# A change to a kernel

A Trainium2 kernel in raw Bass. Each change is traced through the code before it is run; then its result is given, and at the end why.

## The inputs

From the reference program:

~~~python
D_MODEL = 1024
BATCH = 1
SEQ = 1024
DEPTH = 2
NUM_MIXERS = 3
HEAD_DIM = 128
D_INNER = 2 * D_MODEL
MEM_HEADS = 4
MEM_LEN = 256
MIX_HEADS = D_INNER // HEAD_DIM - MEM_HEADS
A_KV_HEADS = MIX_HEADS // 3
A_GROUP = MIX_HEADS // A_KV_HEADS
A_WINDOW = 128
B_GROUPS = ((128, 1), (512, 4), (2048, 16))
NA_ROWS = 8
NA_COLS = 16
GRID_W = 64
ROPE_THETA = 500000.0
ROPE_DIMS = HEAD_DIM // 4
LN_EPS = 1e-5
ALPHA = (2 * DEPTH) ** 0.25
BETA = (8 * DEPTH) ** -0.25
NEG_INF = -1e30
N_A = len(range(0, DEPTH, NUM_MIXERS))
N_B = len(range(1, DEPTH, NUM_MIXERS))
N_C = len(range(2, DEPTH, NUM_MIXERS))
SPLIT_A = (MIX_HEADS * HEAD_DIM, A_KV_HEADS * HEAD_DIM, A_KV_HEADS * HEAD_DIM, MEM_HEADS * HEAD_DIM, D_INNER)
SPLIT_B = (len(B_GROUPS) * MIX_HEADS * HEAD_DIM, MIX_HEADS * HEAD_DIM, MIX_HEADS * HEAD_DIM, MEM_HEADS * HEAD_DIM, D_INNER)
SPLIT_C = (MIX_HEADS * HEAD_DIM, MIX_HEADS * HEAD_DIM, MIX_HEADS * HEAD_DIM, MEM_HEADS * HEAD_DIM, D_INNER)
def setup_inputs(seed: int = 0) -> dict:
    key = jax.random.key(seed)
    ks = jax.random.split(key, 12)
    nrm = jax.random.normal
    f32 = jnp.float32
    x = nrm(ks[0], (BATCH, SEQ, D_MODEL), f32)
    mem = nrm(ks[1], (BATCH, MEM_LEN, D_MODEL), f32)
    w_in_a = nrm(ks[2], (N_A, D_MODEL, sum(SPLIT_A)), f32) * D_MODEL ** -0.5
    sink_a = nrm(ks[3], (N_A, MIX_HEADS), f32)
    w_in_b = nrm(ks[4], (N_B, D_MODEL, sum(SPLIT_B)), f32) * D_MODEL ** -0.5
    w_in_c = nrm(ks[5], (N_C, D_MODEL, sum(SPLIT_C)), f32) * D_MODEL ** -0.5
    rpb_c = nrm(ks[6], (N_C, MIX_HEADS, 2 * NA_ROWS - 1, 2 * NA_COLS - 1), f32) * 0.1
    w_mkv = nrm(ks[7], (DEPTH, D_MODEL, 2 * MEM_HEADS * HEAD_DIM), f32) * D_MODEL ** -0.5
    w_out = nrm(ks[8], (DEPTH, D_INNER, D_MODEL), f32) * (D_INNER ** -0.5 * BETA)
    ln_g = 1.0 + 0.05 * nrm(ks[9], (DEPTH, D_MODEL), f32)
    ln_b = 0.02 * nrm(ks[10], (DEPTH, D_MODEL), f32)
    return {"x": x, "mem": mem, "w_in_a": w_in_a, "sink_a": sink_a, "w_in_b": w_in_b,
            "w_in_c": w_in_c, "rpb_c": rpb_c, "w_mkv": w_mkv, "w_out": w_out,
            "ln_g": ln_g, "ln_b": ln_b}
def setup_inputs(seed=0):
    import zlib
    import numpy as np
    out = dict(_drawn_inputs(seed))
    spreads = {}
    factors = {'mem': 3.847, 'sink_a': 8.0, 'w_mkv': 3.595}
    for name, (base, spread) in spreads.items():
        noise = np.random.default_rng([zlib.crc32(name.encode()), seed]).standard_normal(out[name].shape)
        drawn = base * np.exp(spread * noise) if base else spread * noise
        out[name] = __import__('jax').numpy.asarray(drawn.astype(out[name].dtype))
    for name, factor in factors.items():
        out[name] = (out[name] * factor).astype(out[name].dtype)
    return out
~~~

## The kernel

This version passes the check below. Parts that the changes do not touch are left out, as marked.

~~~python
from contextlib import ExitStack
import numpy as np
import concourse.bass as bass
from concourse import mybir
F32 = mybir.dt.float32
F32R = mybir.dt.float32r
ALU = mybir.AluOpType
ACT = mybir.ActivationFunctionType
P = 128
D = 1024
L = 1024
MEM = 256
# ... lines 13 to 17 left out
D_INNER = 2 * D
DEPTH = 2
# ... lines 20 to 25 left out
KH = 4
HALF = 512
TILES = L // P
NE = D_INNER // P
# ... lines 30 to 41 left out
PRODUCTS = 7
STEPS = 4 * PRODUCTS
PAIRS = (20, 40)
FIRST_PAIR = (0, 20)
TAIL = 14
MKV_STAGES = 4 * DEPTH * MEM_HEADS
OUT_STAGES = 4 * NE
LAYER_STAGE = (MKV_STAGES, MKV_STAGES + PRODUCTS * PAIRS[0] + OUT_STAGES)
OUT_STAGE = (LAYER_STAGE[0] + PRODUCTS * PAIRS[0], LAYER_STAGE[1] + PRODUCTS * PAIRS[1])
STAGES = OUT_STAGE[1] + OUT_STAGES
LAYER_LOAD = (MKV_STAGES, MKV_STAGES + 4 * PAIRS[0] + OUT_STAGES)
# ... lines 53 to 58 stand in the diff
X_OPS = 7
BANKS_X = 4
def layer_of(g):
    return 0 if g < PAIRS[0] else 1
def stage_of(g, j):
    layer = layer_of(g)
    return LAYER_STAGE[layer] + PRODUCTS * (g - FIRST_PAIR[layer]) + j
def load_of(g, m):
    layer = layer_of(g)
    return LAYER_LOAD[layer] + 4 * (g - FIRST_PAIR[layer]) + m
# ... lines 69 to 71 left out
    for layer in range(DEPTH):
# ... lines 73 to 80 left out
class Dest:
# ... lines 82 to 85 left out
    def pieces(self, h):
        first = h * HALF
# ... lines 88 to 110 left out
class Job:
# ... lines 112 to 117 left out
        self.number = 0
        halves = [t // 4 for t in order]
        self.first_half = halves[0]
        self.done = {max(n for n in range(TILES) if halves[n] == h): h for h in range(2)}
        self.free = []
    def bank(self, h):
        return 0 if h == self.first_half else 1
def dilated(v, d):
    return v.rearrange("p (n r) -> p r n", r=d)
def encoder(nc, x, mem, w_in_a, sink_a, w_in_b, w_mkv, w_out, ln_g, ln_b,
            rope_cos, rope_sin, mask_a, mask_b, mask_w, mask_b2, identity, out):
    ctx = ExitStack()
    with ctx:
        def sb(name, shape, dt=F32):
            return ctx.enter_context(nc.sbuf_tensor(name, shape, dt))
        def sem(name):
            return ctx.enter_context(nc.semaphore(name))
        XW = 2 * KH * HALF
# ... lines 136 to 143 stand in the diff
        trig = sb("trig", [P, 2, L])
        cosb, sinb = trig[0:ROPE, 0], trig[0:ROPE, 1]
        soft_in = trig[64:64 + BLOCKS, 0, 0:384].rearrange("p (a g m) -> p a g m", a=2, g=3)
# ... lines 147 to 190 left out
        b_o0 = [at(9216, L), at(10240, L)]
        b_o = [None, at(11264, L), at(12288, L)]
        b_gate = at(13312, L)
# ... lines 194 to 200 stand in the diff
        soft_dram = nc.dram_tensor("soft_scratch", [2, 3 * TILES, P], F32, kind="Internal").ap()
        weight_dram = nc.dram_tensor("weight_scratch", [3, L], F32, kind="Internal").ap()
        x1_dram = nc.dram_tensor("x1_scratch", [TILES, P, D], F32, kind="Internal").ap()
        mem_dram = nc.dram_tensor("mem_scratch", [DEPTH * MEM_HEADS, P, 2 * MEM], F32,
# ... lines 205 to 219 left out
        w_hi = sem("w_hi")
        w_lo = sem("w_lo")
# ... lines 222 to 272 left out
        y_hi = sem("y_hi")
        y_lo = sem("y_lo")
        br_ready = sem("br_ready")
        z_free = sem("z_free")
# ... lines 277 to 344 left out
        for layer in range(DEPTH):
# ... lines 346 to 361 left out
        def a_tiles(q, k):
            tiles = []
            for t in range(TILES):
                lo, hi = max(t - 1, 0), min(t + 2, TILES)
# ... lines 366 to 373 left out
        def b_tiles(g):
            q, tiles = b_q[g], []
            kd = b_k.rearrange("p (r n) -> p r n", r=4)
            if g == 0:
# ... lines 378 to 380 left out
                ends = b_k.rearrange("p (r t n) -> p r t n", r=4, t=TILES)[:, :, 0:TILES:TILES - 1, :]
# ... lines 382 to 401 left out
        def add_outcome(layer, number, o, gate, gate_pair, e, t1, t0, t_store, name, head=None):
# ... lines 403 to 410 left out
        for u in range(KV):
# ... lines 412 to 421 left out
            first = step_at(0, 4 * u + 2, 0)
# ... lines 423 to 493 left out
        for layer in range(DEPTH):
# ... lines 495 to 505 left out
        for layer in range(DEPTH):
# ... lines 507 to 535 left out
        def products(layer):
            return STEPS * PAIRS[layer]
        def s_view(layer, b, n, sink=False):
# ... lines 539 to 541 left out
        def p_view(layer, b, n, sink=False):
# ... lines 543 to 565 left out
        def pair_product(n):
            for layer in range(DEPTH):
                j = n - LAYER_STAGE[layer]
                if 0 <= j < PRODUCTS * PAIRS[layer]:
                    return FIRST_PAIR[layer] + j // PRODUCTS, j % PRODUCTS
            return None
        X_GROUPS = 4 * X_OPS
        def x_number(layer, j, i):
            return 4 + layer * X_GROUPS + 4 * j + i
        def x_source(j, i):
            first, second = slice(0, HALF), slice(HALF, D)
# ... lines 577 to 583 stand in the diff
                engine.wait_ge(row_in[n], 16)
            elif t < TILES - VECTOR_ROWS:
                engine.wait_ge(ln_done, t + 1)
            else:
                engine.wait_ge(ln_done_v, t - (TILES - VECTOR_ROWS) + 1)
        def y_tile_number(layer, h, e):
            return layer * 2 * NE + h * NE + e
        block = ctx.enter_context(nc.Block())
        def finished(n):
            ends = [OUT_STAGE[layer] + 2 * NE * (h + 1) - 1 for layer in range(DEPTH) for h in range(2)]
            if n in ends:
                return br_ready, 8 * (ends.index(n) + 1)
# ... lines 596 to 601 stand in the diff
        @block.sync
        def _(sp):
            nc.sync.dma_start(ident[:, :], identity).then_inc(const_in, 16)
# ... lines 605 to 623 left out
            def load_piece(load):
                slot = load % RAW
                if load >= RAW:
                    sp.wait_ge(w_lo, last_stage(load - RAW) + 1)
                dst, src = raw[:, slot], weight_piece(load)
                if src.ndim == 3:
                    dst = dst.rearrange("p (k n) -> p k n", k=KH)
                nc.sync.dma_start(dst, src).then_inc(raw_in[slot], 16)
# ... lines 632 to 638 left out
            def store_mem(head):
                sp.wait_ge(mv_free, head + 1)
# ... lines 641 to 646 left out
            for n in range(1, MKV_STAGES):
                loads_after(n + AHEAD)
                if n == 4:
                    for dst, src in ((cosb, rope_cos), (sinb, rope_sin), (m_a, mask_a)):
                        nc.sync.dma_start(dst, src).then_inc(const_in, 16)
# ... lines 652 to 656 left out
            def load_memory(layer, i, dst):
                nc.sync.dma_start(dst, mem_dram[layer * MEM_HEADS + i]).then_inc(mem_kv_in[i], 16)
            def store_outputs(layer, T):
                for number, o, _, _, _, _, t_store, name, _ in outcomes[layer]:
                    if t_store == T:
                        sp.wait_ge(y_done, y_ready(layer, number))
                        nc.sync.dma_start(y_dram[number], o).then_inc(stored[name], 16)
            def memory_a(T):
                if T == step_at(0, 14, 0):
                    for b in range(2):
                        sp.wait_ge(mkv_out[b], 8 * DEPTH * MEM_HEADS)
                    load_memory(0, 0, a_kv[0])
                    load_memory(0, 1, a_kv[1])
                for i, when in ((0, step_at(0, 17, 26)), (1, step_at(0, 18, 14))):
                    if T == when:
                        sp.wait_ge(pv_done, tile_count(jobs[0][HEADS + i], TILES - 1) + 1)
# ... lines 673 to 690 left out
            def values(T):
                for i in range(HEADS):
                    if T == step_at(1, 3 * i + 2, 8):
                        sp.wait_ge(t_free, values_filled(i))
                        if i > 0:
                            sp.wait_ge(rows_4_in, 32 * i)
                            sp.wait_ge(rows_16_in, 32 * i)
# ... lines 698 to 700 left out
                    if T == step_at(1, 3 * i + 2, 14):
                        sp.wait_ge(values_out, 16 * (i + 1))
                        if i > 0:
                            sp.wait_ge(pv_done, tile_count(jobs[1][3 * i - 1], TILES - 1) + 1)
# ... lines 705 to 712 left out
            def exchange(T):
                for i in range(HEADS):
                    s = T - step_at(1, 3 * i + 5, 0)
                    if s == 0:
                        stat = x_no[1, stat_time(i), "stat"]
                        sp.wait_ge(t_free, stat + 1)
                        for src, dst in soft_places(soft_rows_of(i)):
                            nc.sync.dma_start(dst, src).then_inc(soft_out, 16)
                        sp.wait_ge(soft_out, 16 * PLACES * (i + 1))
                        for g, d in enumerate(DIL):
                            for a in range(2):
                                src = soft_dram[a, g * TILES:(g + 1) * TILES, :
# ... lines 725 to 729 left out
                    if s == 16:
                        sp.wait_ge(comb, 11 * (i + 1))
                        nc.sync.dma_start(weight_dram.rearrange("g (b m) -> b g m", b=BLOCKS),
                                          weight).then_inc(weight_out, 16)
                    if s == 18:
                        sp.wait_ge(weight_out, 16 * (i + 1))
                        if i < HEADS - 1:
                            sp.wait_ge(t_free, values_filled(i + 1))
                        else:
                            sp.wait_ge(pv_done, tile_count(jobs[1][3 * HEADS], TILES - 1) + 1)
                        load_weights(0)
                    if s == 29:
                        sp.wait_ge(mixed, 10 * i + 3)
# ... lines 743 to 746 left out
            def memory_b(T):
                if T == step_at(1, 3, 2):
                    sp.wait_ge(c22_done, FIRST_PAIR[1] + 3)
                    sp.wait_ge(c21_done, FIRST_PAIR[1] + 3)
                    nc.sync.dma_start(mq_dram, b_gate).then_inc(spilled, 16)
                if T == step_at(1, 37, 4):
                    sp.wait_ge(pv_done, tile_count(jobs[1][3 * HEADS - 3], TILES - 1) + 1)
                    sp.wait_ge(values_out, 16 * HEADS)
                    sp.wait_ge(spilled, 16)
                    nc.sync.dma_start(b_vbuf[0], mq_dram).then_inc(mq_in, 16)
                if T == step_at(1, 36, 14):
                    sp.wait_ge(y_done, y_ready(1, HEADS - 2))
                    load_memory(1, 0, kv_b[0])
                if T == step_at(1, 37, 2):
                    sp.wait_ge(pv_done, tile_count(jobs[1][3 * HEADS - 2], TILES - 1) + 1)
# ... lines 762 to 765 left out
            def run(layer):
                for T in steps(layer):
                    if layer == 1:
                        values(T)
                        exchange(T)
                        memory_b(T)
# ... lines 772 to 779 stand in the diff
                        loads_after(LAYER_STAGE[layer] + T // 4 + AHEAD)
            def load_y_of(layer):
                def load_y(h, e):
                    n = y_tile_number(layer, h, e)
                    if h * NE + e >= 2:
                        sp.wait_ge(y_lo, n - 1)
                    if h == 0:
                        sp.wait_ge(*store_done[layer, e])
                    nc.sync.dma_start(y_raw[:, e % 2, :], y_dram[e, :, h * HALF:(h + 1) * HALF]
                                      ).then_inc(y_full[e % 2], 16)
                return load_y
            def out_projection(layer, residual, dst):
                load_y = load_y_of(layer)
                for h in range(2):
                    for e in range(NE):
                        n = OUT_STAGE[layer] + 2 * (h * NE + e)
                        loads_after(n + AHEAD)
                        if h == 0 and e == 4:
                            for name in stored:
                                if stores_after[layer][name]:
                                    sp.wait_ge(stored[name], 16 * stores_after[layer][name])
                            if layer == 1:
                                sp.wait_ge(rows_out, 16 * TILES)
# ... lines 803 to 808 left out
                        if h == 0 and e == 13:
                            nc.sync.dma_start(b_row, ln_b[layer].partition_broadcast(P)
                                              ).then_inc(gb_in, 16)
                            if layer == 0:
                                for m, src in ((m_b, mask_b), (m_w, mask_w), (m_b2, mask_b2)):
                                    nc.sync.dma_start(m, src).then_inc(mask_in, 16)
# ... lines 815 to 818 left out
                for t in range(TILES - VECTOR_ROWS):
                    sp.wait_ge(ln_done, layer * (TILES - VECTOR_ROWS) + t + 1)
                    nc.sync.dma_start(dst[t], rows[:, t, :]).then_inc(rows_out, 16)
                for t in range(TILES - VECTOR_ROWS, TILES):
                    sp.wait_ge(ln_done_v, layer * VECTOR_ROWS + t - (TILES - VECTOR_ROWS) + 1)
                    nc.sync.dma_start(dst[t], rows[:, t, :]).then_inc(rows_out, 16)
# ... lines 825 to 829 left out
            sp.wait_ge(rows_out, 16 * TILES * DEPTH)
        @block.gpsimd
        def _(pool):
# ... lines 833 to 843 left out
            def norms(layer):
                for h in range(2):
                    for t in range(4 * h, 4 * h + 4):
                        n = layer * TILES + t
                        pool.wait_ge(ln_aggr, n + 1)
                        nc.gpsimd.tensor_tensor(rstd[:, t, 0:1], mv[:, t, 1:2], power[:, 0:1],
                                                ALU.add).then_inc(ln_eps, 1)
# ... lines 851 to 861 left out
                    for t in range(4 * h, 4 * h + 4 - (VECTOR_ROWS if h == 1 else 0)):
                        pool.wait_ge(ln_scaled, layer * TILES + t + 1)
                        nc.gpsimd.tensor_tensor(rows[:, t, :], rows[:, t, :], b_row,
                                                ALU.add).then_inc(ln_done, 1)
# ... lines 866 to 871 left out
        def _(pe):
            def rows_to_columns(number, source, ready=None):
                if ready is not None:
                    pe.wait_ge(*ready)
# ... lines 876 to 882 stand in the diff
                n = 4 * layer + i + 1
                if j in (0, 5):
                    wait_rows(pe, layer, i)
                    ready = None
                elif j == 3:
                    wait_rows(pe, layer, 4 + i)
                    ready = None
# ... lines 890 to 896 stand in the diff
                w_l = ring[:, n % RING, 1, k * P:(k + 1) * P]
                nc.tensor.matmul(dst, w_h, x_h, start=start, stop=False, skip_group_check=again)
                nc.tensor.matmul(dst, w_h, x_l, start=False, stop=False, skip_group_check=again)
                return nc.tensor.matmul(dst, w_l, x_h, start=False, stop=stop,
                                        skip_group_check=again)
            def product_begins(g, j):
                layer = layer_of(g)
                first = g == FIRST_PAIR[layer]
                pe.wait_ge(w_lo, stage_of(g, j) + 1)
                if first:
                    pe.wait_ge(xt_lo, x_number(layer, j, 3) + 1)
# ... lines 908 to 915 stand in the diff
                    pe.wait_ge(c21_done, g)
                if j >= 2:
                    pe.wait_ge((r1_done, r5_done, r2_done, c12_done, c22_done)[j - 2], g + 1)
            def product_step(g, j, k):
                dst = PB[(g + (j in (1, 3, 5))) % 2][:, :]
                mm = three_parts(dst, stage_of(g, j), k, xs[:, j, 0, k, :], xs[:, j, 1, k, :],
                                 start=(k == 0 and j in (0, 1, 5)),
                                 stop=(k == KH - 1), again=True)
                if k == KH - 1:
                    mm.then_inc(prod, 1)
            def fill(layer, T):
# ... lines 927 to 932 left out
                for c, source in enumerate(sources):
                    mm = nc.tensor.transpose(TB[x_n % 2][:, c * P:(c + 1) * P], source, ident[:, :])
                mm.then_inc(t_ready, 1)
# ... lines 936 to 944 left out
            def transposes(layer, job, n):
# ... lines 946 to 954 left out
                for c, (_, k0) in enumerate(chunks):
                    mm = nc.tensor.transpose(TB[x_n % 2][:, c * P:(c + 1) * P], p[:, k0:k0 + P],
                                             ident[:, :])
                mm.then_inc(t_ready, 1)
            def outputs(layer, job, n):
                t, count = job.order[n], tile_count(job, n)
                if n == 0 and job.number > 0:
                    pe.wait_ge(o_free, 2 * job.number)
# ... lines 963 to 965 left out
                dst = OB[job.bank(t // 4)][:, (t % 4) * P:(t % 4 + 1) * P]
                chunks = job.tiles[t][4]
                for c, (v, _) in enumerate(chunks):
                    mm = nc.tensor.matmul(dst, job.values(v), pT[layer][count % 2][:, c * P:(c + 1) * P],
                                          start=(c == 0), stop=(c == len(chunks) - 1))
                mm.then_inc(pv_done, 1)
            def statistics(T):
                x_n = x_no[1, T, "stat"]
                pe.wait_ge(exp_done, tile_count(jobs[1][3 * stats_at[T] + 2], TILES - 1) + 1)
                pe.wait_ge(t_free, x_n - 1)
                for a in range(2):
                    mm = nc.tensor.transpose(TB[x_n % 2][0:3 * TILES, a * P:(a + 1) * P],
                                             soft[:, a, 0:3, :].rearrange("p g t -> p (g t)"),
                                             ident[:, :])
                mm.then_inc(t_ready, 1)
# ... lines 981 to 1005 left out
            def memory_projection():
# ... lines 1007 to 1010 left out
                for n in range(MKV_STAGES):
                    block, half = n // 2, n % 2
                    head, kv = block // 2, block % 2
                    pe.wait_ge(w_lo, n + 1)
                    if half == 0 and block >= 2:
                        pe.wait_ge(mk_free, block - 1)
                    for k in range(KH):
                        mm = three_parts(PB[kv][:, 0:MEM], n, k, mem_cols[:, 0, half * KH + k, :],
                                         mem_cols[:, 1, half * KH + k, :],
                                         start=(half == 0 and k == 0), stop=(half == 1 and k == 3))
                    mm.then_inc(prod, 1)
                    if n % 4 == 2:
# ... lines 1023 to 1025 left out
                        for f in range(2):
                            mm = nc.tensor.transpose(SB[head % 2][:, f * P:(f + 1) * P],
                                                     mem_vT[head % 2][:, f * P:(f + 1) * P],
                                                     ident[:, :])
                        mm.then_inc(mv_ready, 1)
                    if 4 <= n < 28:
                        x_group(0, (n - 4) // 4, n % 4)
            def out_projection(layer):
# ... lines 1034 to 1037 left out
                copied_out = [(s_free, tiles), (s_free, tiles), (freed[0], g + 1),
                              (t_free, transposed), (t_free, transposed),
                              (o_free, 2 * (jobs[layer][-1].number + 1)),
                              (o_free, 2 * (jobs[layer][-1].number + 1)), (freed[1], g + 1)]
                base = OUT_STAGE[layer]
                def is_split(h, e):
                    pe.wait_ge(w_lo, base + 2 * (h * NE + e) + 2)
                    pe.wait_ge(y_lo, y_tile_number(layer, h, e) + 1)
                def add_to(h, e, b, first=False, last=False, ends=False):
                    t, c = b // 2, b % 2
                    n = base + 2 * (h * NE + e) + c
                    if first:
                        if h == 0:
# ... lines 1051 to 1086 stand in the diff
            out_projection(0)
            run(1)
            out_projection(1)
        @block.scalar
        def _(act):
# ... lines 1092 to 1103 stand in the diff
            def evicted(dst, src, factor):
                if factor == 1.0:
                    return nc.scalar.copy(dst, src)
                return nc.scalar.mul(dst, src, factor)
            def first_part(g, h, j, done):
                dest = pairs[g].dests[0]
                if h == 0 and g == 0:
                    for b in range(2):
                        act.wait_ge(mkv_out[b], 8 * DEPTH * MEM_HEADS)
                if h == 0 and g == FIRST_PAIR[1]:
                    act.wait_ge(ln_done, TILES - VECTOR_ROWS)
                    act.wait_ge(ln_done_v, VECTOR_ROWS)
                act.wait_ge(*product_done(g, j))
# ... lines 1117 to 1119 left out
            def fifth_part(layer, g):
# ... lines 1121 to 1128 left out
                act.wait_ge(*product_done(g, 1))
                evicted(r5, PB[1 - g % 2][:, :], pairs[g].dests[1].factor).then_inc(r5_done, 1)
            def last_part(g):
# ... lines 1132 to 1134 left out
                act.wait_ge(*product_done(g, 6))
# ... lines 1136 to 1138 left out
            def fill(layer, T):
                _, sources, vbuf, first = fills[layer][T]
                x_n = x_no[layer, T, "fill"]
                act.wait_ge(t_ready, x_n + 1)
                nc.scalar.copy(vbuf[:, first:first + HALF], TB[x_n % 2][:, :]).then_inc(t_free, 1)
# ... lines 1144 to 1149 left out
            def statistics(T):
                i, x_n = stats_at[T], x_no[1, T, "stat"]
                if i < HEADS - 1:
                    act.wait_ge(c22_done, FIRST_PAIR[1] + 3 * i + 5)
                else:
                    act.wait_ge(rope_done, len(rope_no))
                act.wait_ge(t_ready, x_n + 1)
                nc.scalar.copy(soft_rows_of(i).rearrange("p a n -> p (a n)"),
                               TB[x_n % 2][0:3 * TILES, 0:2 * P]).then_inc(t_free, 1)
# ... lines 1159 to 1190 left out
            def keys_in_runs(i):
                act.wait_ge(*ready(FIRST_PAIR[1] + 3 * i + 1, 0, 0))
                nc.scalar.copy(b_k16.rearrange("p (a b m) -> p a b m", a=4, b=4),
# ... lines 1194 to 1201 left out
                nc.scalar.activation(r5, pairs[g].dests[e].buf[:, h * HALF:(h + 1) * HALF], ACT.Tanh,
                                     scale=0.5).then_inc(tanh_done, 1)
            def exponentials(i):
# ... lines 1205 to 1217 stand in the diff
                    if pair is not None:
                        first_part(pair.g, 0, 0, r1_done)
                    pair = pair_at(layer, T, 8)
                    if pair is not None:
                        fifth_part(layer, pair.g)
                    pair = pair_at(layer, T, 12)
                    if pair is not None:
                        first_part(pair.g, 1, 2, r2_done)
                    pair = pair_at(layer, T, STEPS)
                    if pair is not None:
                        last_part(pair.g)
                    if T < STEPS and T % 4 == 0:
                        for op in X_BEFORE[layer][T // 4]:
# ... lines 1231 to 1257 left out
            def memory_projection():
# ... lines 1259 to 1263 left out
                for n in range(MKV_STAGES):
# ... lines 1265 to 1269 left out
                    if n % 4 == 1:
                        act.wait_ge(*finished(n))
                        nc.scalar.copy(mem_vT[head % 2], PB[0][:, 0:MEM]).then_inc(mk_free, 1)
                    if n % 4 == 3:
# ... lines 1274 to 1276 left out
                        act.wait_ge(*finished(n))
                        nc.scalar.copy(mem_out[head % 2][:, 0:MEM], PB[1][:, 0:MEM]
                                       ).then_inc(mk_free, 1)
                        nc.scalar.copy(mem_out[head % 2][:, MEM:2 * MEM], SB[head % 2][:, 0:MEM]
                                       ).then_inc(mv_free, 1)
            def out_projection(layer):
                for q in range(2 * NE):
                    n = OUT_STAGE[layer] + 2 * q
                    if n + AHEAD < STAGES:
                        split_hi(n + AHEAD)
                    if q + 1 < 2 * NE:
                        y_tile(layer, q + 1)
# ... lines 1289 to 1298 stand in the diff
            run(1)
            out_projection(1)
        @block.vector
        def _(dve):
            def two(dst, a, b, op):
                return nc.vector.scalar_tensor_tensor(out=dst, in0=a, scalar=1.0, in1=b,
                                                      op0=ALU.mult, op1=op)
# ... lines 1306 to 1313 stand in the diff
                if due is not None and due[1] == 1:
                    second_sum(due[0])
            def quarter(g, m):
# ... lines 1317 to 1319 left out
            def first_sum(g):
                if g > 0:
                    dve.wait_ge(w_lo, stage_of(g - 1, 2) + 1)
                two(sums[:, 0], quarter(g, 0), quarter(g, 1), ALU.add).then_inc(s1_done, 1)
            def second_sum(g):
                dve.wait_ge(w_lo, stage_of(g, 1) + 1)
                two(sums[:, 0], sums[:, 0], quarter(g, 2), ALU.subtract).then_inc(s2_done, 1)
            def third_sum(g):
                dve.wait_ge(s1_done, g + 1)
                two(raw[:, load_of(g, 0) % RAW], quarter(g, 2), quarter(g, 0), ALU.subtract).then_inc(s3_done, 1)
            def fourth_sum(g):
                if g > 0:
                    dve.wait_ge(w_lo, stage_of(g - 1, 3) + 1)
                dve.wait_ge(s2_done, g + 1)
# ... lines 1334 to 1340 stand in the diff
                columns_lo(x_number(layer, j, i), xs[:, j, 1, :, cols], xs[:, j, 0, :, cols])
            def token_sums(layer, i):
                wait_rows(dve, layer, i)
                wait_rows(dve, layer, 4 + i)
                two(t1_rows[:, i, :], rows[:, 4 + i, 0:HALF], rows[:, i, 0:HALF], ALU.subtract).then_inc(t1_done, 1)
            def second_token_sums(layer, i):
                dve.wait_ge(t1_done, 4 * layer + i + 1)
                two(t2_rows[:, i, :], rows[:, 4 + i, HALF:D], t1_rows[:, i, :], ALU.subtract).then_inc(t2_done, 1)
            def third_token_sums(layer, i):
                two(t3_rows[:, i, :], rows[:, 4 + i, HALF:D], rows[:, 4 + i, 0:HALF], ALU.subtract
# ... lines 1351 to 1356 left out
            def summed(g, e, h, j, bank_, before, done):
                dest = pairs[g].dests[e]
                dve.wait_ge(*product_done(g, j))
                dve.wait_ge(before, g + 1)
# ... lines 1361 to 1385 left out
            def turn_ends(key):
# ... lines 1387 to 1389 left out
                for (view, _), (b, _) in zip(dest.views(h, ROPE), turned_views(dest, h)):
                    add = two(view, view, b, ALU.add)
                add.then_inc(rope_done, 1)
# ... lines 1393 to 1398 left out
            def sink_columns(job):
                if job.number:
                    dve.wait_ge(exp_done, TILES * job.number)
# ... lines 1402 to 1446 left out
            def weights_end(i):
# ... lines 1448 to 1454 left out
                nc.vector.tensor_tensor(w_sum, w_sum, z_tok[:, 2, :], ALU.add).then_inc(comb, 1)
# ... lines 1456 to 1461 left out
            def mix(i, h, part):
                cols, n = slice(h * HALF, (h + 1) * HALF), 10 * i + 5 * h
                o = [o[:, cols] for o in (b_o0[i % 2], b_o[1], b_o[2])]
                if part < 3:
                    if part == 0:
                        dve.wait_ge(weight_in, 16 * (2 * i + h + 1))
                        dve.wait_ge(o_free, 2 * jobs[1][3 * i + 2].number + 2)
                    two(o[part], o[part], wT[:, part, :], ALU.mult).then_inc(mixed, 1)
                elif part == 3:
                    dve.wait_ge(mixed, n + 2)
                    two(o[0], o[0], o[1], ALU.add).then_inc(mixed, 1)
                else:
                    dve.wait_ge(mixed, n + 4)
                    two(o[0], o[0], o[2], ALU.add).then_inc(mixed, 1)
            def output(layer, T):
                number, h = y_at[layer][T]
                _, o, gate, g, e, _, _, _, head = outcomes[layer][number]
                cols = slice(h * HALF, (h + 1) * HALF)
                dve.wait_ge(gate_done, gate_no[g, e, h] + 1)
                if head is not None:
                    dve.wait_ge(mixed, 10 * head + 5 * h + 5)
                    two(o[:, cols], o[:, cols], gate[:, cols], ALU.mult).then_inc(y_done, 1)
                    return
                job = jobs[layer][number if layer == 0 else number + 2 * HEADS]
                dve.wait_ge(o_free, 2 * job.number + 2)
                nc.vector.scalar_tensor_tensor(out=o[:, cols], in0=o[:, cols], scalar=0.5,
# ... lines 1488 to 1496 stand in the diff
                    pair = pair_at(layer, T, 16)
                    if pair is not None:
                        summed(pair.g, 0, 1, 3, PB[1 - pair.g % 2], r2_done, c12_done)
                    pair = pair_at(layer, T, 20)
                    if pair is not None:
                        if pair.g == FIRST_PAIR[1]:
                            dve.wait_ge(rows_out, 16 * TILES)
                        if pair.g == FIRST_PAIR[1] + 5:
                            dve.wait_ge(spilled, 16)
                        summed(pair.g, 1, 1, 4, PB[pair.g % 2], r5_done, c22_done)
                    pair = pair_at(layer, T, 24)
# ... lines 1508 to 1523 stand in the diff
                    for when, weight_sum in ((3, first_sum), (15, third_sum)):
                        pair = pair_at(layer, T, when)
                        if pair is not None and pair.g + 1 < FIRST_PAIR[layer] + PAIRS[layer]:
                            weight_sum(pair.g + 1)
                    for job in jobs[layer]:
                        if job.sink is not None and job.start == T:
                            sink_columns(job)
                    due = tile_at(layer, T, LAG_MASK)
                    if due is not None:
                        mask(layer, *due)
                    due = tile_at(layer, T, LAG_NORM)
                    if due is not None and due[0].whole:
# ... lines 1536 to 1583 left out
            def out_projection(layer):
# ... lines 1585 to 1592 left out
                def add(h, b):
                    t, cols = 4 * h + b // 2, slice((b % 2) * HALF, (b % 2 + 1) * HALF)
                    if b % 2 == 0:
                        dve.wait_ge(res_in[t], 16 * (layer + 1))
                    dve.wait_ge(br_ready, layer * 16 + h * 8 + b + 1)
                    nc.vector.scalar_tensor_tensor(out=rows[:, t, cols], in0=rows[:, t, cols],
                                                   scalar=ALPHA, in1=BB[b][:, :],
                                                   op0=ALU.mult, op1=ALU.add).then_inc(z_free, 1)
                def statistics(t):
                    n = layer * TILES + t
                    dve.wait_ge(z_free, 2 * n + 2)
                    for k in range(2):
                        nc.vector.bn_stats(stats[:, t, k, :], rows[:, t, k * HALF:(k + 1) * HALF]
                                           ).then_inc(ln_stat, 1)
                    dve.wait_ge(ln_stat, 2 * n + 2)
                    nc.vector.bn_aggr(mv[:, t, :], stats[:, t, :, :].rearrange("p a b -> p (a b)")
                                      ).then_inc(ln_aggr, 1)
                def norm(t):
                    h, m = t // 4, layer * 4 + t % 4 + 1
                    if h == 0:
                        dve.wait_ge(ln_rstd, layer * TILES + t + 1)
                        nc.vector.tensor_scalar(rows[:, t, :], rows[:, t, :], mv[:, t, 0:1],
                                                rstd[:, t, 1:2], ALU.subtract, ALU.mult
                                                ).then_inc(ln_normal[0], 1)
                    dve.wait_ge(ln_normal[h], m)
                    dve.wait_ge(gb_in, 32 * (layer + 1))
                    two(rows[:, t, :], rows[:, t, :], g_row, ALU.mult).then_inc(ln_scaled, 1)
# ... lines 1620 to 1655 stand in the diff
            run(1)
            out_projection(1)
def shape_constants():
# ... lines 1659 to 1692 left out
~~~

## The check

Each version is built for the chip and then run in the instruction-level simulator with its race detector on. The run must end, and the outputs must be finite and agree with the reference within bounds. A version can fail by a data race, a semaphore race, a deadlock, NaN or inf, wrong values, a read of memory that it has not written, or a refusal by the build. The simulator fills memory that was never written with NaN and refuses most reads of bytes that still belong to an earlier tile. The race detector takes semaphore waits and drains, with what follows from them, as order. Queue order serves between TensorE's matmuls and transposes, except in the row-tile case below; on another engine it does not order a compute instruction's write after an earlier compute instruction's read, whatever the distance. It also counts as data races, when nothing orders them, two engines on one PSUM bank and 32-partition quadrant, reads included; two matmuls from different row tiles of one tiling mode into one bank and quadrant; and two Pool instructions in which different Q7 cores both read or both write the same 16 partitions, the cores being counted from each operand's start partition. A wait on an engine's compute instruction covers its earlier compute instructions. Most reads of SBUF or PSUM bytes last written under another tensor's name are refused, padding included.

## Change 1, to the kernel above

~~~diff
--- before.py
+++ after.py
@@ -53,6 +53,7 @@
 OUT_LOAD = (LAYER_LOAD[0] + 4 * PAIRS[0], LAYER_LOAD[1] + 4 * PAIRS[1])
 LOADS = OUT_LOAD[1] + OUT_STAGES
 RAW, RING, AHEAD = 6, 4, 3
+LATE = 4
 LAG_MASK, LAG_EXP, LAG_NORM, LAG_T, LAG_PV, LAG_OUT = 1, 2, 3, 5, 7, 8
 VECTOR_ROWS = 4
 BRANCH_BANKS = (2, 3, 0, 4, 5, 6, 7, 1)
@@ -136,8 +137,11 @@
         x_ops = sb("x_ops", [P, X_OPS * XW], F32R)
         xs = x_ops.rearrange("p (j a k n) -> p j a k n", j=X_OPS, a=2, k=KH)
         mem_cols = x_ops[:, 6 * XW:7 * XW].rearrange("p (a k n) -> p a k n", a=2, k=2 * KH)
-        y_split = x_ops[:, 2 * XW:2 * XW + 2048].rearrange("p (s a n) -> p s a n", s=2, a=2)
-        y_raw = x_ops[:, 2 * XW + 2048:2 * XW + 3072].bitcast(F32).rearrange("p (s n) -> p s n", s=2)
+        Y_SLOTS = 2 + LATE
+        y_split = x_ops[:, 2 * XW:2 * XW + 1024 * Y_SLOTS].rearrange("p (s a n) -> p s a n",
+                                                                     s=Y_SLOTS, a=2)
+        y_raw = x_ops[:, 4 * XW - 1024:4 * XW].bitcast(F32).rearrange("p (s n) -> p s n", s=2)
+        late = x_ops[:, 4 * XW:4 * XW + 2048 * LATE].rearrange("p (s a n) -> p s a n", s=2 * LATE, a=2)
         raw = sb("raw", [P, RAW, HALF])
         sums = sb("sums", [P, 2, HALF])
         ring = sb("ring", [P, RING, 2, HALF], F32R)
@@ -194,7 +198,7 @@
         b_s = [at(16384 + 256 * b, 256) for b in range(3)]
         bank = [ctx.enter_context(nc.psum_tensor(f"bank{i}", [P, HALF], F32)) for i in range(8)]
         PB, SB, TB, OB = bank[0:2], bank[2:4], bank[4:6], bank[6:8]
-        XB = bank[4:8]
+        XB = (bank[4:8], bank[2:6])
         BB = [bank[b] for b in BRANCH_BANKS]
         v_dram = nc.dram_tensor("v_scratch", [L, DH], F32, kind="Internal").ap()
         y_dram = nc.dram_tensor("y_scratch", [NE, P, L], F32, kind="Internal").ap()
@@ -577,7 +581,7 @@
             return (rows[:, i, first], t1_rows[:, i, :], t2_rows[:, i, :], rows[:, 4 + i, second],
                     t3_rows[:, i, :], rows[:, i, second], t1_rows[:, i, :])[j]
         X_BEFORE = (((6,), (), (), (), (), (), ()),
-                    ((0,), (1, 2), (3,), (4,), (5, 6), (), ()))
+                    ((), (1, 2), (3,), (4,), (5, 6), (), ()))
         def wait_rows(engine, layer, t):
             if layer == 0:
                 n = (0, 0, 2, 2, 1, 1, 3, 3)[t]
@@ -596,6 +600,28 @@
             return prod, n + 1 - sum(e < n for e in ends)
         def product_done(g, j):
             return finished(stage_of(g, j))
+        def late_piece(n):
+            for layer in range(DEPTH):
+                if 0 <= n - OUT_STAGE[layer] < OUT_STAGES:
+                    place = (n - OUT_STAGE[layer]) % (2 * NE) - 2 * (NE - LATE)
+                    return place if place >= 0 else None
+            return None
+        def split_slot(n):
+            place = late_piece(n)
+            return ring[:, n % RING] if place is None else late[:, place]
+        def slot_before(n):
+            if late_piece(n) is not None:
+                layer = 0 if n < OUT_STAGE[0] + OUT_STAGES else 1
+                first_half = n - OUT_STAGE[layer] < 2 * NE
+                return OUT_STAGE[layer] - 1 if first_half else n - 2 * NE
+            n -= RING
+            while late_piece(n) is not None:
+                n -= RING
+            return n if n >= 0 else None
+        def y_slot(e):
+            return e % 2 if e < NE - LATE else 2 + e - (NE - LATE)
+        def x_bank(number):
+            return XB[0 if number < 4 + X_GROUPS else 1][number % BANKS_X]
         loads_behind = {}
         for load in range(RAW, LOADS):
             loads_behind.setdefault(last_stage(load - RAW), []).append(load)
@@ -772,8 +798,8 @@
                     else:
                         memory_a(T)
                     store_outputs(layer, T)
-                    if T == products(layer) - 15:
-                        sp.wait_ge(*product_done(FIRST_PAIR[layer] + PAIRS[layer] - 1, 2))
+                    if T == products(layer) - 11:
+                        sp.wait_ge(*product_done(FIRST_PAIR[layer] + PAIRS[layer] - 1, 3))
                         for e in range(2):
                             load_y_of(layer)(0, e)
                     if T < products(layer) and T % 4 == 3:
@@ -876,7 +902,7 @@
                 if number >= BANKS_X:
                     pe.wait_ge(xt_lo, number - BANKS_X + 1)
                 for k in range(4):
-                    mm = nc.tensor.transpose(XB[number % BANKS_X][:, k * P:(k + 1) * P],
+                    mm = nc.tensor.transpose(x_bank(number)[:, k * P:(k + 1) * P],
                                              source[:, k * P:(k + 1) * P], ident[:, :])
                 mm.then_inc(xt_ready, 1)
             def x_group(layer, j, i):
@@ -890,7 +916,7 @@
                 else:
                     ready = {1: t1_done, 2: t2_done, 4: t3_done, 6: t4_done}[j], n
                 if layer == 1 and j == 0:
-                    pe.wait_ge(z_free, 8 + BRANCH_BANKS.index(4 + i) + 1)
+                    pe.wait_ge(z_free, 8 + BRANCH_BANKS.index(2 + i) + 1)
                 rows_to_columns(x_number(layer, j, i), x_source(j, i), ready)
             def three_parts(dst, n, k, x_h, x_l, start, stop, again=False):
                 w_h = ring[:, n % RING, 0, k * P:(k + 1) * P]
@@ -908,8 +934,8 @@
                     if j == 0 and layer == 0:
                         pe.wait_ge(mk_free, 2 * DEPTH * MEM_HEADS)
                         pe.wait_ge(mv_free, DEPTH * MEM_HEADS)
-                    if j == 0 and layer == 1:
-                        pe.wait_ge(z_free, 16)
+                    if j < 2 and layer == 1:
+                        pe.wait_ge(z_free, 8 + BRANCH_BANKS.index(j) + 1)
                 if j == 0 and not first:
                     pe.wait_ge(c11_done, g)
                 if j == 1 and not first:
@@ -1051,36 +1077,30 @@
                             pe.wait_ge(*copied_out[b])
                         else:
                             pe.wait_ge(z_free, layer * 16 + b + 1)
-                    y_h = y_split[:, e % 2, 0, t * P:(t + 1) * P]
-                    y_l = y_split[:, e % 2, 1, t * P:(t + 1) * P]
-                    mm = nc.tensor.matmul(BB[b][:, :], y_h, ring[:, n % RING, 0, :],
-                                          start=first, stop=False)
+                    w, y = split_slot(n), y_split[:, y_slot(e), :, t * P:(t + 1) * P]
+                    mm = nc.tensor.matmul(BB[b][:, :], y[:, 0], w[:, 0, :], start=first, stop=False)
                     if last and b == 7:
                         mm.then_inc(prod, 1)
-                    nc.tensor.matmul(BB[b][:, :], y_h, ring[:, n % RING, 1, :],
-                                     start=False, stop=False)
-                    mm = nc.tensor.matmul(BB[b][:, :], y_l, ring[:, n % RING, 0, :],
-                                          start=False, stop=last)
+                    nc.tensor.matmul(BB[b][:, :], y[:, 0], w[:, 1, :], start=False, stop=False)
+                    mm = nc.tensor.matmul(BB[b][:, :], y[:, 1], w[:, 0, :], start=False, stop=last)
                     if last:
                         mm.then_inc(br_ready, 1)
                     elif ends:
                         mm.then_inc(prod, 1)
-                def last_two(h):
-                    lead = 5
-                    is_split(h, NE - 2)
-                    for b in range(lead):
-                        add_to(h, NE - 2, b)
-                    is_split(h, NE - 1)
-                    for b in range(8):
-                        add_to(h, NE - 1, b, last=True)
-                        if b + lead < 8:
-                            add_to(h, NE - 2, b + lead, ends=b + lead >= 6)
                 for h in range(2):
-                    for e in range(NE - 2):
+                    for e in range(NE - LATE):
                         is_split(h, e)
                         for b in range(8):
                             add_to(h, e, b, first=e == 0, ends=b >= 6)
-                    last_two(h)
+                    for t in range(4):
+                        for e in range(NE - LATE, NE):
+                            if t == 0:
+                                is_split(h, e)
+                            for c in range(2):
+                                add_to(h, e, 2 * t + c, last=e == NE - 1, ends=t == 3)
+                        if layer == 0 and h == 1 and t >= 2:
+                            for i in ((0, 1, 2), (3,))[t - 2]:
+                                x_group(1, 0, i)
             pe.wait_ge(const_in, 16)
             memory_projection()
             run(0)
@@ -1092,12 +1112,13 @@
             def split_hi(n):
                 src, (s, value) = source(n)
                 act.wait_ge(s, value)
-                if n >= RING:
-                    act.wait_ge(*finished(n - RING))
-                nc.scalar.copy(ring[:, n % RING, 0, :], src).then_inc(w_hi, 1)
+                before = slot_before(n)
+                if before is not None:
+                    act.wait_ge(*finished(before))
+                nc.scalar.copy(split_slot(n)[:, 0, :], src).then_inc(w_hi, 1)
             def columns_hi(number, dst):
                 act.wait_ge(xt_ready, number + 1)
-                nc.scalar.copy(dst, XB[number % BANKS_X][:, :].rearrange("p (k n) -> p k n", k=4)
+                nc.scalar.copy(dst, x_bank(number)[:, :].rearrange("p (k n) -> p k n", k=4)
                                ).then_inc(xt_hi, 1)
             def x_group(layer, j, i):
                 columns_hi(x_number(layer, j, i), xs[:, j, 0, :, i * P:(i + 1) * P])
@@ -1205,13 +1226,14 @@
                 act.wait_ge(comb, 11 * i + 6)
                 nc.scalar.activation(weight, weight, ACT.Exp).then_inc(comb_exp, 1)
             def y_tile(layer, q):
-                n, slot = layer * 2 * NE + q, q % 2
+                slot = q % 2
                 act.wait_ge(y_full[slot], 16 * (layer * NE + q // 2 + 1))
                 if q == 0:
                     act.wait_ge(*product_done(FIRST_PAIR[layer] + PAIRS[layer] - 1, 2))
-                if q >= 2:
-                    act.wait_ge(*finished(OUT_STAGE[layer] + 2 * (q - 2) + 1))
-                nc.scalar.copy(y_split[:, slot, 0, :], y_raw[:, slot, :]).then_inc(y_hi, 1)
+                before = q - (2 if q < NE else NE if q % NE >= NE - LATE else 2 + LATE if q < NE + 2 else 2)
+                if before >= 0:
+                    act.wait_ge(*finished(OUT_STAGE[layer] + 2 * before + 1))
+                nc.scalar.copy(y_split[:, y_slot(q % NE), 0, :], y_raw[:, slot, :]).then_inc(y_hi, 1)
             def run(layer):
                 for T in steps(layer):
                     pair = pair_at(layer, T, 4)
@@ -1289,10 +1311,15 @@
                     if n + 1 + AHEAD < STAGES:
                         split_hi(n + 1 + AHEAD)
                 for t in range(4, TILES):
+                    if layer == 0 and t == 6:
+                        for i in range(3):
+                            x_group(1, 0, i)
                     act.wait_ge(ln_mean, 2 * (layer * 4 + t - 3))
                     nc.scalar.activation(rows[:, t, :], rows[:, t, :], ACT.Identity,
                                          bias=rstd[:, t, 0:1], scale=rstd[:, t, 1:2]
                                          ).then_inc(ln_normal[1], 1)
+                if layer == 0:
+                    x_group(1, 0, 3)
             memory_projection()
             run(0)
             out_projection(0)
@@ -1306,8 +1333,8 @@
             def split_lo(n):
                 src, _ = source(n)
                 dve.wait_ge(w_hi, n + 1)
-                two(ring[:, n % RING, 1, :], src, ring[:, n % RING, 0, :].bitcast(F32),
-                    ALU.subtract).then_inc(w_lo, 1)
+                slot = split_slot(n)
+                two(slot[:, 1, :], src, slot[:, 0, :].bitcast(F32), ALU.subtract).then_inc(w_lo, 1)
                 due = pair_product(n)
                 if due is not None and due[1] == 0 and due[0] in FIRST_PAIR:
                     first_sum(due[0])
@@ -1334,7 +1361,7 @@
                 two(sums[:, 1], quarter(g, 3), sums[:, 0], ALU.subtract).then_inc(s4_done, 1)
             def columns_lo(number, dst, hi):
                 dve.wait_ge(xt_hi, number + 1)
-                two(dst, XB[number % BANKS_X][:, :].rearrange("p (k n) -> p k n", k=4), hi.bitcast(F32),
+                two(dst, x_bank(number)[:, :].rearrange("p (k n) -> p k n", k=4), hi.bitcast(F32),
                     ALU.subtract).then_inc(xt_lo, 1)
             def x_group(layer, j, i):
                 cols = slice(i * P, (i + 1) * P)
@@ -1488,9 +1515,9 @@
                                                in1=gate[:, cols], op0=ALU.mult, op1=ALU.mult
                                                ).then_inc(y_done, 1)
             def y_tile(layer, q):
-                slot = q % 2
+                slot = y_slot(q % NE)
                 dve.wait_ge(y_hi, layer * 2 * NE + q + 1)
-                two(y_split[:, slot, 1, :], y_raw[:, slot, :], y_split[:, slot, 0, :].bitcast(F32),
+                two(y_split[:, slot, 1, :], y_raw[:, q % 2, :], y_split[:, slot, 0, :].bitcast(F32),
                     ALU.subtract).then_inc(y_lo, 1)
             def run(layer):
                 for T in steps(layer):
@@ -1508,16 +1535,12 @@
                     if pair is not None:
                         summed(pair.g, 0, 0, 5, PB[1 - pair.g % 2], r1_done, c11_done)
                     if T < STEPS and T % 4 == 0:
+                        for op in X_BEFORE[layer][T // 4]:
+                            for i in range(4):
+                                x_group(layer, op, i)
                         if layer == 1 and T in (4, 8):
                             for i in range(4):
                                 (third_token_sums, fourth_token_sums)[T // 4 - 1](1, i)
-                        for op in X_BEFORE[layer][T // 4]:
-                            for i in range(4):
-                                x_group(layer, op, i)
-                        if layer == 1 and T == 0:
-                            for i in range(4):
-                                token_sums(1, i)
-                                second_token_sums(1, i)
                     pair = pair_at(layer, T, 23)
                     if pair is not None and pair.g + 1 < FIRST_PAIR[layer] + PAIRS[layer]:
                         fourth_sum(pair.g + 1)
@@ -1620,36 +1643,37 @@
                     if t >= TILES - VECTOR_ROWS:
                         dve.wait_ge(ln_scaled, layer * TILES + t + 1)
                         two(rows[:, t, :], rows[:, t, :], b_row, ALU.add).then_inc(ln_done_v, 1)
-                for q in range(NE - 1):
+                for q in range(NE):
                     stage_pair(q)
-                n = OUT_STAGE[layer] + 2 * NE - 2
-                for b in range(3):
-                    add(0, b)
-                y_tile(layer, NE)
-                split_lo(n + AHEAD)
-                for b in range(3, 7):
-                    add(0, b)
-                split_lo(n + 1 + AHEAD)
-                add(0, 7)
-                for q in range(NE, 2 * NE - 1):
+                for t in range(4):
+                    add(0, 2 * t)
+                    add(0, 2 * t + 1)
+                    statistics(t)
+                for q in range(NE, 2 * NE):
                     stage_pair(q)
-                    if q < NE + 4:
-                        statistics(q - NE)
-                    elif q < NE + 8:
+                    if NE + 4 <= q < NE + 8:
                         norm(q - NE - 4)
-                n = OUT_STAGE[layer] + 4 * NE - 2
-                for b in range(8):
-                    add(1, b)
-                    if b % 2 == 1:
-                        statistics(4 + b // 2)
-                    if b == 2 and n + AHEAD < STAGES:
-                        split_lo(n + AHEAD)
-                if n + 1 + AHEAD < STAGES:
-                    split_lo(n + 1 + AHEAD)
+                if layer == 0:
                     third_sum(FIRST_PAIR[1])
                     fourth_sum(FIRST_PAIR[1])
-                for t in range(4, TILES):
-                    norm(t)
+                for i in range(4):
+                    add(1, 2 * i)
+                    add(1, 2 * i + 1)
+                    statistics(4 + i)
+                    if layer == 0 and i == 3:
+                        for k in range(3):
+                            x_group(1, 0, k)
+                    if i > 0:
+                        norm(3 + i)
+                        if layer == 0:
+                            token_sums(1, i - 1)
+                            second_token_sums(1, i - 1)
+                if layer == 0:
+                    x_group(1, 0, 3)
+                norm(7)
+                if layer == 0:
+                    token_sums(1, 3)
+                    second_token_sums(1, 3)
             memory_projection()
             run(0)
             out_projection(0)
~~~

### Trace

1. Hunks in order.
- `LATE = 4`.
- `x_ops` re-cut: `Y_SLOTS = 6`, new `y_split`, `y_raw`, `late`.
- `XB` becomes two bank sets.
- `X_BEFORE[1][0]` is emptied.
- New helpers: `late_piece`, `split_slot`, `slot_before`, `y_slot`, `x_bank`.
- SP: first y loads move to `products - 11` and wait for product 3.
- PE: bank by `x_bank`, changed `z_free` waits, last four e in t-major order, `x_group(1, 0, i)` inside layer 0's output.
- ACT: waits by `slot_before`, y slots, early x groups.
- DVE: `split_slot`, y slots, changed order of sums, adds, statistics, norms and token sums.

2. Space inside `x_ops`. XW = 2*4*512 = 4096. `y_split` is 8192..14336 (j=2 and half of j=3), `y_raw` 15360..16384 (end of j=3), `late` 16384..24576 (j=4, j=5). The shape 8*2*512 = 8192 fits. `mem_cols` starts at 24576. No overlap and no growth.

3. Does y data land on operands still being read? `y_raw` sits in j=3, and SP now waits `product_done(..., 3)`. ACT's q=0 waits for product 2, and slots 0..3 lie in j=2. Slots 4 and 5, in j=3, are first written at q=14 behind `finished` of e=12, after every product on PE. Product 3 needs stages that were split up to three ahead and `r5_done`, neither of which depends on what SP issues after this wait, so SP's later wait is met. Closed by those lines.

4. Slot reuse. Stages: MKV 32, LAYER_STAGE (32, 236), OUT_STAGE (172, 516), STAGES 580. With offsets from OUT_STAGE, offset 24 has place 0 and offset 31 place 7. `slot_before` gives OUT_STAGE-1 in the first half, which is the last product and so after all reads of j=4 and j=5. Offset 56 gives 24. Offset 32 walks 28, 24 (late), 20. Offset 36 gives 32. Offset 64 walks 60, 56, 52. Each is the true previous user of that ring slot.

5. y slots. q=12: before 10, slot 2 fresh. q=16: before 10, slot 0 last used by e=10. q=17: 11. q=18: 16. q=28: 12, slot 2. q=31: 15, slot 5. All are the real last readers. DVE reads `y_raw[:, q % 2]` while the slot differs, as needed.

6. Does `prod` still count in stage order? In the t-major part `ends=t == 3` gives e=12 b6, b7 (stages 24, 25), then 26..29. For e=15, b6 raises only `br_ready`, and b7's first matmul raises `prod` for stage 30, after b6 in queue. The Trainium skill's TensorE page states that matmuls complete in program order. Stage 31 is met by `br_ready` 8. The count matches `finished`. `br_ready` also rises in order b=0..7.

7. First-half hang? DVE now does `stage_pair(15)` before any add. It needs offsets 33 and 34 (previous users 21 and 22) and y tile 16 (before 10), none of which depends on a branch being added. Then `add(0, ...)` frees banks, and PE's second half waits `z_free` b+1. No cycle.

8. Second half. `stage_pair(31)` in layer 0 splits offsets 65 and 66, with previous users 53 and 54, so it is independent of the late group. Its y tile 32 and, in layer 1, stages past 579 must be guarded. The body of `stage_pair` is left out. ACT's matching loop guards both, and nothing printed shows the DVE form lacking them.

9. New transposes in layer 0's output. Number = 32+i, so banks 2, 3, 4, 5. The waits are 8+index+1: bank 2 is 9, bank 3 is 10, bank 4 (index 3) is 12, bank 5 (index 4) is 13. Those are the adds of b = 0, 1, 3, 4. After t=2 PE transposes i=0..2, and remaining t=3 uses banks 7 and 1. i=3 goes into bank 5 after b=4 is added. `xt_lo` needs 29..32, and layer 0 ended at 32. No two engines share a bank: `columns_lo` waits `xt_hi`.

10. Cycle among the four engines? PE's groups 0..2 need `z_free` 12 and `ln_done` 3. Rows 0..3 are normalised at q=20..23, and `z_free` 12 comes at DVE's i=1. ACT scales rows 4 and 5 first, then waits `xt_ready` 33..35. DVE i=1 norm(4) needs ACT row 4, hence `ln_mean` 2 from Pool after statistics(4). i=2 norm(5) needs row 5. i=3 adds wait `br_ready` 16, which PE reaches without further DVE help, then `x_group` 0..2 waits `xt_hi` 35, already issued by ACT. norm(6) needs ACT row 6, after those groups. `x_group(1, 0, 3)` waits `xt_hi` 36, which ACT gives after row 7, whose statistics are done. The order closes provided Pool computes each row's mean within its row loop. The visible loop reads `ln_aggr, n + 1` per row; its continuation is left out.

11. Products of layer 1. g=20: j=0 goes to `PB[0]`, wait 8+2+1 = 11; j=1 to `PB[1]`, wait 16. Correct banks. j=0 also waits `xt_lo` 36. Later x groups use banks 2..5, which overlap SB and TB, yet the first pair waits `xt_lo` for each j through 6, before any score can follow on PE.

12. Do the x group writes hit live data? Group j=0 writes 0..4096, outside y and late. j=4 and j=5 overwrite `late` at T=12 and 16, each behind `xt_ready` of transposes queued after all output matmuls. A wait on PE covers its earlier reads.

13. Token sums. `token_sums(1, i-1)` follows norm(3+i), which raised `ln_done_v` i; `wait_rows` for 4+i-1 asks exactly i. t1 and t2 are ready before PE's T=4 groups. `third_token_sums` at T=4 precedes j=4 at T=12. Where `t1_rows` and `t2_rows` lie is left out, so an alias with `g_row` or `b_row`, still in use now, cannot be checked.

14. Weight sums. `third_sum(20)` and `fourth_sum(20)` still follow splits 64 and 65, as their `s1_done` and `s2_done` waits require. Loads 176..179 need `w_lo` up to offset 61, already given.

15. The riskiest new access is the transposes into banks 2..5 during the output. It is closed by `pe.wait_ge(z_free, 8 + BRANCH_BANKS.index(2 + i) + 1)`. Residual risk is in the unprinted guards, Pool loop and aliases. The forecast is a pass.

Verdict before the run: it passes the check (chance of passing: 74 in 100).

### Result

The version deadlocked.

~~~text
DeadlockException: Deadlock detected!
simulate(): machine quiescent with 38 timeline(s) still parked — deadlock:
  core 0 I-1572: parked on SemWait { wait: SyncWait { sync_type: semaphore, id: 199, ant_name: Some("ln_aggr"), wait_mode: sem_ge_imm, wait_value: Some(1), wait_reg: None }, receive_overhead_ns: 35 }
  core 0 I-16244: parked on SemWait { wait: SyncWait { sync_type: semaphore, id: 124, ant_name: Some("prod"), wait_mode: sem_ge_imm, wait_value: Some(198), wait_reg: None }, receive_overhead_ns: 8 }
  core 0 I-22100: parked on SemWait { wait: SyncWait { sync_type: semaphore, id: 185, ant_name: Some("y_hi"), wait_mode: sem_ge_imm, wait_value: Some(15), wait_reg: None }, receive_overhead_ns: 7 }
[cut]
~~~

## Trying a fix

The message, cut after three waits, shows `prod` at 198, `y_hi` at 15 and `ln_aggr` at 1. ACT's `y_tile(0, 14)` takes `before` = 12 and calls `finished(172 + 25)`, which is `prod` 198. DVE's `y_tile(0, 14)` waits for `y_hi` 15; Pool's `ln_aggr` 1 lies behind it. The new t-major loop raises `prod` for stages 196 and 197 only at t=3. Before that, at t=0, `is_split(0, 14)` needs `y_lo` 15, so PE, ACT and DVE wait in a circle. q=15, with `before` = 13, has the same fault. The changed `before` line is at fault: slots 4 and 5 are fresh in the first half. A repair must still cover product 3's reads; e=11 does, and precedes the t-major group. Second-half waits name finished groups.

~~~diff
--- before.py
+++ after.py
@@ -1231,5 +1231,6 @@
                 if q == 0:
                     act.wait_ge(*product_done(FIRST_PAIR[layer] + PAIRS[layer] - 1, 2))
-                before = q - (2 if q < NE else NE if q % NE >= NE - LATE else 2 + LATE if q < NE + 2 else 2)
+                before = (min(q - 2, NE - LATE - 1) if q < NE else
+                          q - (NE if q % NE >= NE - LATE else 2 + LATE if q < NE + 2 else 2))
                 if before >= 0:
                     act.wait_ge(*finished(OUT_STAGE[layer] + 2 * before + 1))
~~~

For q=14 and q=15 `before` becomes 11, so ACT waits for `prod` 196, raised before the t-major group. Slots 4 and 5 then fill and PE can finish the half, in both layers. Every product read of j=3 precedes that count. No space or semaphore count changes. The main risk is what the first fault hid: the left-out guards of `stage_pair`, Pool's row loop, and where `t1_rows` and `t2_rows` lie while `g_row` is still in use. Chance of passing: 77 in 100.

The patched version passed the check.

The passing run bears out the stated cycle; the patched version was not run on a chip. The patch cures it and gives up nothing: q=13 already makes ACT wait for e=11, so q=14 and q=15 gain no order. "Second-half waits name finished groups" is false for q=18 to 27, which name e=0 to 9 of their own half; they end before the t-major part. `prod` 196 is layer 0's count; layer 1's is 538. "The changed `before` line is at fault" needs a qualification: for q below `NE` the change left the old rule of q - 2 as it was, and the fault is that rule under PE's new order.

## Why change 1 failed

The deciding rule comes from the code: a wait cannot be met when the increment that it needs lies behind that same wait. A chip would hang too, since the Trainium skill's debugging page lists unsatisfiable semaphore waits as a cause of hangs. Before the change, PE issued every matmul of a piece before `is_split` of the second piece after it, so the rule of q - 2 could always be met.

The trace in hindsight. Step 5 went wrong. It says "All are the real last readers" but goes from q=12 to q=16 without computing q=13, 14 or 15. Even q=12 contradicts it: the step itself calls slot 2 fresh. Slots 4 and 5 have no earlier y reader in that half.

Step 3 named the fatal wait, "first written at q=14 behind `finished` of e=12", and took it as protection without asking when e=12 finishes. Step 6 had the other half: stages 24 and 25 are counted only at t = 3. Joining the two with `if t == 0` before `is_split(h, e)` exposes the cycle.

Step 7's "No cycle" tested stages 33 and 34 and y tile 16, not the tiles PE needs before t = 3. The patched version keeps the t-major order and passes.

To carry over. When a loop is turned so that several pieces stay open together, recompute every producer's buffer wait for each of those pieces. Check that the awaited increment comes before the consumer's first wait for the piece that the producer is about to write, and treat a wait on a fresh slot as a possible cycle rather than as safety.
